# A change to a kernel

A Trainium2 kernel in raw Bass. Each change is traced through the code before it is run; then its result is given, and at the end why.

## The inputs

From the reference program:

~~~python
D_MODEL = 1024
BATCH = 1
SEQ = 128
DEPTH = 2
DEC_BATCH = 1
DEC_SEQ = 1024
PAST_LEN = 128
GRID_W = 64
NORM_EPS = 1e-6
SSD_HEADS = 8
SSD_HEAD_DIM = 64
SSD_STATE = 64
SSD_GROUPS = 2
SSD_CONV = 3
SSD_CHUNK = 64
SSD_WIDTH = SSD_HEADS * SSD_HEAD_DIM
SSD_BC = SSD_GROUPS * SSD_STATE
SSD_XBC = SSD_WIDTH + 2 * SSD_BC
SSD_IN = SSD_WIDTH + SSD_XBC + 2 * SSD_HEADS
NA_HEADS = 8
NA_HEAD_DIM = 64
NA_WIDTH = NA_HEADS * NA_HEAD_DIM
NA_IN = 3 * NA_WIDTH
NA_WIN_ROWS = 8
NA_WIN_COLS = 16
NA_SCALE = NA_HEAD_DIM ** -0.5
GLA_HEADS = 4
GLA_DK = 64
GLA_DV = 128
GLA_QK = GLA_HEADS * GLA_DK
GLA_V = GLA_HEADS * GLA_DV
GLA_RANK = 16
GLA_GATE_NORM = 16.0
HGRN_HEADS = 4
HGRN_DK = 64
HGRN_DV = 128
HGRN_QK = HGRN_HEADS * HGRN_DK
HGRN_V = HGRN_HEADS * HGRN_DV
LIN_CHUNK = 16
IN_L0 = SSD_IN + NA_IN
IN_L1 = 2 * GLA_QK + 2 * GLA_V + 2 * GLA_RANK + 3 * HGRN_QK + 2 * HGRN_V
MIX_OUT = D_MODEL
FFN_DIM = 2816
FFN_CONV = 3
kernel_name = 'hybrid_diffusion_trunk_step'
~~~

The reference program's inputs, by name, type and shape:

~~~text
x_prompt: float32 [1, 128, 1024]
x_sample: float32 [1, 1024, 1024]
cache_na_k_l0: float32 [1, 8, 128, 64]
cache_na_v_l0: float32 [1, 8, 128, 64]
state_ssd_fwd_l0: float32 [1, 8, 64, 64]
state_ssd_bwd_l0: float32 [1, 8, 64, 64]
state_gla_fwd_l1: float32 [1, 4, 64, 128]
state_gla_bwd_l1: float32 [1, 4, 64, 128]
state_hgrn_fwd_l1: float32 [1, 4, 64, 128]
state_hgrn_bwd_l1: float32 [1, 4, 64, 128]
c: float32 [1, 1024]
c_ctx: float32 [1024]
w_ada: float32 [2, 1024, 6144]
b_ada: float32 [2, 6144]
norm_w: float32 [2, 2, 1024]
ffn_w_up: float32 [2, 1024, 5632]
ffn_conv_w: float32 [2, 3, 5632]
ffn_conv_b: float32 [2, 5632]
ffn_w_down: float32 [2, 2816, 1024]
w_in_l0: float32 [1024, 2832]
w_out_l0: float32 [1024, 1024]
ssd_conv_w_l0: float32 [3, 768]
ssd_conv_b_l0: float32 [768]
ssd_dt_bias_l0: float32 [2, 8]
ssd_a_log_l0: float32 [2, 8]
ssd_d_l0: float32 [8]
ssd_norm_w_l0: float32 [512]
na_q_norm_l0: float32 [64]
na_k_norm_l0: float32 [64]
na_rpb_l0: float32 [8, 15, 31]
w_in_l1: float32 [1024, 3360]
w_out_l1: float32 [1024, 1024]
gla_wa2_l1: float32 [2, 16, 256]
gla_ba2_l1: float32 [2, 256]
gla_norm_w_l1: float32 [128]
hgrn_lb_logits: float32 [2, 2, 256]
hgrn_norm_w_l1: float32 [128]
~~~

## The kernel

This version passes the check below. Parts that the changes do not touch are left out, as marked.

~~~python
from contextlib import ExitStack
import concourse.bass as bass
from concourse import mybir
F32 = mybir.dt.float32
F32R = mybir.dt.float32r
BF16 = mybir.dt.bfloat16
I16 = mybir.dt.int16
ACT = mybir.ActivationFunctionType
ALU = mybir.AluOpType
AX = mybir.AxisListType
P = 128
D = 1024
KT = D // P
CTX = 128
LAT = 1024
TOK = CTX + LAT
NT = TOK // P
BLK = 384
NB = TOK // BLK
# ... lines 20 to 32 left out
    def sb(self, name, shape, dt=F32):
        return self.stack.enter_context(self.nc.sbuf_tensor(f"{self.tag}__{name}", shape, dt))
    def banks(self, n):
        return [self.stack.enter_context(self.nc.psum_tensor(f"{self.tag}__bank{i}", [P, 512], F32)) for i in range(n)]
    def sem(self, name, for_pool_dma=False):
        s = self.stack.enter_context(self.nc.semaphore(f"{self.tag}__{name}"))
        if not for_pool_dma:
            self.sems.append(s)
        return s
# ... lines 42 to 66 left out
        ps = s.banks(slots)
# ... lines 68 to 127 left out
def norm(nc, tag, l, which, x_t, ones, eps, mods, gains, h_hi, h_lo):
    shift = (SH1, SH2)[which]
    with Scope(nc, tag) as s:
# ... lines 131 to 135 left out
        ps = s.banks(NB)
# ... lines 137 to 139 left out
        with nc.Block() as block:
            @block.scalar
            def _(act):
# ... lines 143 to 150 left out
                for k in range(KT):
                    act.wait_ge(shifted, 2 * (k + 1))
                    act.activation(h_hi[:, k, :], h[:, k % 2, :], ACT.Copy).then_inc(hi_done, 1)
# ... lines 154 to 201 left out
def conv_ffn(nc, tag, l, d, x_t, mods, h_hi, h_lo):
    units = KT * NB
    with Scope(nc, tag) as s:
# ... lines 205 to 211 left out
        ps = s.banks(8)
# ... lines 213 to 217 left out
        def groups(eng, first, body, last=None):
# ... lines 219 to 224 left out
        with nc.Block() as block:
# ... lines 226 to 251 left out
            def _(act):
                def hi_up(t, half, wait=True):
# ... lines 254 to 256 left out
                    act.activation(up["hi"][:, half, :], up["raw"][:, half, :], ACT.Copy)\
                        .then_inc(up["hi_done"], 1)
                def hi_down(m, j, wait=True):
                    act.wait_ge(dn_arrived, 16 * (2 * m + j + 1))
                    if wait:
                        act.wait_ge(dn_mm, units * m)
                    act.activation(dn_hi[:, j, :], dn_raw[:, :], ACT.Copy).then_inc(dn_hi_done, 1)
                def evict(t, half, wait=True):
# ... lines 265 to 268 left out
                    for b in range(NB):
                        act.wait_ge(up_mm, 6 * t + 3 * half + b + 1)
                        for lo, hi, at in ((0, CTX, 1), (CTX, BLK, CTX + 2)) if b == 0 else \
                                ((b * BLK, (b + 1) * BLK, b * BLK + 2),):
                            last = act.activation(u[:, half, at:at + hi - lo],
                                                  ps[3 * half + b][:, lo - b * BLK:hi - b * BLK], ACT.Copy)
                        last.then_inc(evicted, 1)
                def gate(t, slot, group, wait):
# ... lines 277 to 279 left out
                    if wait:
                        act.wait_ge(dn_mm, units * (group - 1))
                    act.activation(g_hi[:, slot, :], ca[:, :], ACT.Copy).then_inc(g_hi_done, 1)
# ... lines 283 to 316 left out
            def _(pe):
# ... lines 318 to 330 left out
                def down(m, par, wait=True):
                    pe.wait_ge(g_lo_done, 2 * m + 2)
                    pe.wait_ge(dn_lo_done, 2 * m + 2)
                    for v in range(units):
                        k, b = divmod(v, NB)
                        if wait or v >= 2:
                            pe.wait_ge(x_added, units * m + v - 1)
# ... lines 338 to 358 left out
            def _(dve):
# ... lines 360 to 369 left out
                def taps(t, half, n, wait=True):
# ... lines 371 to 378 left out
                    for a, b, at in URANGES:
                        out = ca[:, a:b] if half == 0 else u[:, 0, at:at + b - a]
                        w = cw[:, bass.ds(t, 1), half, :].rearrange("p a n -> p (a n)")
                        if n == 0:
                            op = dve.tensor_scalar(out, u[:, half, at:at + b - a], w[:, 1:2], w[:, 3:4],
                                                   ALU.mult, ALU.add)
                        else:
                            off, tap = ((-1, 0), (1, 2))[n - 1]
                            op = dve.scalar_tensor_tensor(out, u[:, half, at + off:at + off + b - a],
                                                          w[:, tap:tap + 1], out, ALU.mult, ALU.add)
                        op.then_inc(tapped, 1)
                def product(t):
                    dve.wait_ge(silu_done, t + 1)
                    dve.wait_ge(tapped, 12 * t + 12)
                    for a, b, at in URANGES:
                        dve.tensor_tensor(ca[:, a:b], ca[:, a:b], u[:, 0, at:at + b - a], ALU.mult)\
# ... lines 395 to 399 left out
                def add_x(m, v, again):
                    k, b = divmod(v, NB)
                    dve.wait_ge(dn_mm, units * m + v + 1)
                    if again:
                        dve.wait_ge(x_added, units * (m - 1) + v + 1)
# ... lines 405 to 408 left out
                def tile(m, par, j, last_tile=False, down=True, again=True):
# ... lines 410 to 422 left out
                    for v in range(units if j == 0 and down else 0):
# ... lines 424 to 440 left out
                for v in range(units):
                    add_x(GT - 1, v, True)
TC = 256
def in_project(nc, tag, stored, w_t, w_tok, w_small, h_hi, h_lo, u_t, u_tok, u_small):
# ... lines 445 to 447 left out
    with Scope(nc, tag) as s:
# ... lines 449 to 452 left out
        ps = s.banks(8)
# ... lines 454 to 460 left out
        with nc.Block() as block:
# ... lines 462 to 484 left out
            def split_hi(act, ring, slot, n, free=None):
# ... lines 486 to 488 left out
                act.activation(ring["hi"][:, slot, :], ring["raw"][:, slot, :], ACT.Copy)\
# ... lines 490 to 495 left out
            def _(act):
                def evict_t(i, j, wait=True):
                    if wait:
                        act.wait_ge(t_stored[j], 16 * i)
                    for b in range(NB):
                        act.wait_ge(t_mm, NB * (2 * i + j) + b + 1)
                        act.activation(out_t[:, j, b * BLK:(b + 1) * BLK], ps[3 * j + b][:, 0:BLK], ACT.Copy)\
# ... lines 503 to 519 left out
                if small:
                    act.wait_ge(s_mm, 1)
                    act.activation(out_s[:, :, :], ps[0][:, 0:NT * small].rearrange("p (t n) -> p t n", n=small),
                                   ACT.Copy).then_inc(s_out, 1)
                for c in range(n_tok):
                    for i in range(NT):
# ... lines 526 to 531 left out
                        act.activation(out_tok[:, n % 2, :], ps[6 + n % 2][:, 0:TC], ACT.Copy).then_inc(k_out, 1)
# ... lines 533 to 602 left out
def out_project(nc, tag, l, w_out, y_tok, ident, x_t, mods):
    with Scope(nc, tag) as s:
        y_hi, y_lo = s.sb("y_hi", [P, KT, TOK], F32R), s.sb("y_lo", [P, KT, TOK], F32R)
        w = load_split_ring(s, "w", KT * P)
        ps = s.banks(8)
        turned, y_hi_done, y_lo_done = s.sem("turned"), s.sem("y_hi_done"), s.sem("y_lo_done")
        mm, x_added = s.sem("mm"), s.sem("x_added")
        quads = [(k, i, min(3, NT - i)) for k in range(KT) for i in range(0, NT, 3)]
        with nc.Block() as block:
# ... lines 612 to 618 left out
            def _(act):
                def split(n):
# ... lines 621 to 623 left out
                    act.activation(w["hi"][:, n % 2, :], w["raw"][:, n % 2, :], ACT.Copy).then_inc(w["hi_done"], 1)
                split(0)
                split(1)
                for n, (k, i, m) in enumerate(quads):
                    act.wait_ge(turned, n + 1)
                    act.activation(y_hi[:, k, i * P:(i + m) * P], ps[n % 2][:, 0:m * P], ACT.Copy)\
# ... lines 630 to 633 left out
            def _(pe):
                for n, (k, i, m) in enumerate(quads):
# ... lines 636 to 640 left out
                    last.then_inc(turned, 1)
# ... lines 642 to 678 left out
SSD_H, SSD_P, SSD_G = 8, 64, 2
SSD_W = SSD_H * SSD_P
HG = SSD_H // SSD_G
LIN_H, LIN_K, LIN_V = 8, 64, 128
FWD, BWD = 0, 1
def scan_steps():
    steps, seen, last = [], set(), {}
    order = [(FWD, 0), (BWD, 0)]
    for c in range(1, NT):
        order += [(FWD, c), (BWD, NT - c)]
    for n, (way, c) in enumerate(order):
        state = way if c == 0 else 2 + way
        steps.append((way, c, state, c not in seen, last.get(state)))
        seen.add(c)
        last[state] = n
# ... lines 694 to 696 left out
def conv_rows(s, nc, d_u, n_tiles, ident, cw_src, kept, turned_out, ps):
# ... lines 698 to 703 left out
    turned, copied = s.sem("turned"), s.sem("copied")
# ... lines 705 to 709 left out
    def copy_out(act, j):
        for n, (jj, i, m) in enumerate(jobs):
            if jj == j:
                act.wait_ge(turned, n + 1)
                act.activation(turned_out[j](i, m), ps[n % 2][:, 0:m * P].rearrange("p (t n) -> p t n", n=P),
                               ACT.Copy).then_inc(copied, 1)
    with nc.Block() as block:
        @block.sync
        def _(sp):
            sp.dma_start(cw[:, :, :], cw_src).then_inc(ready, 16)
            sp.wait_ge(padded, 1)
            for j in range(n_tiles):
                if j >= 2:
                    sp.wait_ge(tapped, 6 * (j - 1))
                for a, b, at in URANGES:
                    sp.dma_start(u[:, j % 2, at:at + b - a], d_u[j, :, a:b]).then_inc(arrived[j % 2], 16)
        @block.vector
        def _(dve):
            dve.memset(u[:, :, :], 0.0).then_inc(padded, 1)
            dve.wait_ge(ready, 16)
            for j in range(n_tiles):
# ... lines 731 to 733 left out
                for n in range(3):
                    if n:
                        dve.wait_ge(tapped, 6 * j + 2 * n)
                    for a, b, at in URANGES:
                        if n == 0:
                            op = dve.tensor_scalar(acc[:, j % 2, a:b], u[:, j % 2, at:at + b - a], cw[:, j, 1:2],
                                                   cw[:, j, 3:4], ALU.mult, ALU.add)
                        else:
                            off, tap = ((-1, 0), (1, 2))[n - 1]
                            op = dve.scalar_tensor_tensor(acc[:, j % 2, a:b], u[:, j % 2, at + off:at + off + b - a],
# ... lines 744 to 747 left out
        def _(act):
            for j in range(n_tiles):
                act.wait_ge(tapped, 6 * (j + 1))
                if j >= 2 and upto[j - 2]:
                    act.wait_ge(turned, upto[j - 2])
# ... lines 753 to 757 left out
        def _(pe):
            for n, (j, i, m) in enumerate(jobs):
# ... lines 760 to 765 left out
                last.then_inc(turned, 1)
def ssd(nc, tag, d, y_tok, ident, tri, ones, eps):
    steps = scan_steps()
    with Scope(nc, tag) as s:
# ... lines 770 to 776 left out
        ps = s.banks(8)
# ... lines 778 to 782 left out
        state = s.sb("state", [P, 4, HG * SSD_P])
# ... lines 784 to 797 left out
        sums_mm, diff_mm, score_mm = s.sem("sums_mm"), s.sem("diff_mm"), s.sem("score_mm")
# ... lines 799 to 801 left out
        scaled, y_step, y_done, faded, s_done = (s.sem("scaled"), s.sem("y_step"), s.sem("y_done"), s.sem("faded"),
                                                 s.sem("s_done"))
# ... lines 804 to 807 left out
        with nc.Block() as block:
            @block.sync
            def _(sp):
                sp.dma_start(dt[:, :, :, :].rearrange("p t w h -> p (t w h)"), d["u0_small"]).then_inc(dt_in, 16)
                sp.dma_start(row[:, :], d["ssd_row"]).then_inc(row_in, 16)
                sp.dma_start(state[:, 2:4, :], d["ssd_state"]).then_inc(state_in, 16)
                sp.dma_start(z[:, :, :], d["u0_tok"][:, :, 0:SSD_W].rearrange("t p n -> p t n")).then_inc(z_in, 16)
                sp.wait_ge(s_done, 2)
                sp.dma_start(d["o_ssd"], state[:, 0:2, :]).then_inc(out, 16)
                sp.wait_ge(out, 16)
            @block.scalar
            def _(act):
# ... lines 820 to 825 left out
                for n in range(n_steps):
                    act.wait_ge(sums_mm, n + 1)
                    if n >= 2:
                        act.wait_ge(s_done, n - 1)
# ... lines 830 to 877 left out
            def _(pe):
                def sums(n):
# ... lines 880 to 889 left out
                    if n >= 2:
                        pe.wait_ge(s_done, n - 1)
# ... lines 892 to 895 left out
                    last.then_inc(score_mm, 1)
# ... lines 897 to 904 left out
                def outputs(n):
                    way, c, st_, _, before = steps[n]
                    pe.wait_ge(w_done, n + 1)
                    pe.wait_ge(xdt_done, n + 1)
                    if n >= 1:
                        pe.wait_ge(y_done, n)
                    for h in range(SSD_H):
                        last = pe.matmul(ps[5][:, h * SSD_P:(h + 1) * SSD_P], w[:, n % 2, h, :],
                                         xdt[:, n % 2, h * SSD_P:(h + 1) * SSD_P], start=True, stop=True)
                    last.then_inc(intra_mm, 1)
                    if before is not None:
                        pe.wait_ge(s_done, before + 1)
                    if n >= 1:
                        pe.wait_ge(scaled, n)
                    for q in range(SSD_G):
                        rows = slice(q * SSD_P, (q + 1) * SSD_P)
                        last = pe.matmul(ps[6 + q][:, 0:256], q_t[rows, c * P:(c + 1) * P],
                                         state[rows, st_, :], start=True, stop=True)
                    last.then_inc(inter_mm, 1)
                    pe.wait_ge(xw_done, n + 1)
                    pe.wait_ge(sm_done, min(n + 2, n_steps))
                    for q in range(SSD_G):
                        rows = slice(q * SSD_P, (q + 1) * SSD_P)
                        last = pe.matmul(ps[1][rows, 256:512], k_tok[:, c, rows], xw[:, n % 2, q * 256:(q + 1) * 256],
                                         start=True, stop=True)
                    last.then_inc(state_mm, 1)
# ... lines 931 to 934 left out
                for n in range(n_steps):
                    if n + 1 < n_steps:
                        sums(n + 1)
                    outputs(n)
            @block.vector
            def _(dve):
                dve.memset(state[:, 0:2, :], 0.0).then_inc(zeroed, 1)
# ... lines 942 to 968 left out
                def weigh(n):
                    way, c, _, _, _ = steps[n]
                    dve.wait_ge(score_mm, n + 1)
# ... lines 972 to 985 left out
                def gather(n):
# ... lines 987 to 990 left out
                    if n >= 2:
                        dve.wait_ge(y_done, n - 1)
# ... lines 993 to 998 left out
                    for q in range(SSD_G):
                        rows = slice(q * SSD_P, (q + 1) * SSD_P)
                        e = e3[rows, n % 2, 2 * SSD_H + q * HG:2 * SSD_H + (q + 1) * HG]
                        sr = state[rows, st_, :].rearrange("p (h v) -> p h v", v=SSD_P)
# ... lines 1003 to 1005 left out
                    dve.tensor_tensor(state[:, st_, :], state[:, st_, :], ps[1][:, 256:512], ALU.add)\
                        .then_inc(s_done, 1)
                    dve.wait_ge(intra_mm, n + 1)
                    dve.wait_ge(scaled, n + 1)
                    if first:
                        dve.tensor_tensor(y, t1[:, n % 2, :], ps[5][:, :], ALU.add).then_inc(y_done, 1)
                    else:
# ... lines 1013 to 1016 left out
                        dve.tensor_tensor(y, y, t1[:, n % 2, :], ALU.add).then_inc(y_done, 1)
                weigh(0)
                for n in range(n_steps):
# ... lines 1020 to 1024 left out
                    before = steps[n][4]
                    if before is not None:
                        dve.wait_ge(s_done, before + 1)
                    gather(n)
                dve.wait_ge(y_done, n_steps)
# ... lines 1030 to 1042 left out
GRID_W, GRID_H = 64, LAT // 64
WIN_R, WIN_C = 8, 16
NA_H, NA_D = 8, 64
PAIRS = NA_H // 2
LOC = WIN_R * GRID_W
KEYS = LOC + CTX
def na(nc, tag, d, y_tok, ident, eps):
    units = [(r, p) for r in range(GRID_H) for p in range(PAIRS)] + [(None, h) for h in range(NA_H)]
    with Scope(nc, tag) as s:
# ... lines 1052 to 1058 left out
        ps = s.banks(8)
# ... lines 1060 to 1159 left out
        turned, copied, pv_mm, stored = s.sem("turned"), s.sem("copied"), s.sem("pv_mm"), s.sem("stored")
        n_units = len(units)
        def window(r):
            return min(max(r - WIN_R // 2, 0), GRID_H - WIN_R)
        with nc.Block() as block:
            @block.tensor
            def _(pe):
                pe.wait_ge(loaded, 96)
                def score(n):
                    r, p = units[n]
                    if n >= 2:
                        pe.wait_ge(biased, n - 1)
                    if r is None:
                        rows = slice(64 * (p % 2), 64 * (p % 2) + 64)
                        pe.matmul(ps[2 + n % 2][:, 0:CTX], q_ctx[rows, p // 2, :], k_t[rows, p // 2, 0:CTX],
                                  start=True, stop=True).then_inc(scored, 1)
                        return
                    q = q_two[:, p, r, :, :].rearrange("p e c -> p (e c)")
                    at = CTX + window(r) * GRID_W
                    pe.matmul(ps[n % 2][:, :], q, k_t[:, p, at:at + LOC], start=True, stop=True)
                    pe.matmul(ps[2 + n % 2][:, 0:CTX], q, k_old[:, p, :], start=True, stop=True).then_inc(scored, 1)
                def turn(n):
                    r, p = units[n]
# ... lines 1183 to 1188 left out
                    last.then_inc(turned, 1)
                def values(n):
                    r, p = units[n]
# ... lines 1192 to 1207 left out
                for i in range(n_units + 3):
                    if i < n_units:
                        score(i)
                    if 0 <= i - 2 < n_units:
# ... lines 1212 to 1215 left out
            def _(dve):
# ... lines 1217 to 1220 left out
                def scores(n):
                    r, p = units[n]
                    dve.wait_ge(scored, n + 1)
                    if n >= 3:
                        dve.wait_ge(turned, n - 2)
# ... lines 1226 to 1239 left out
                def weigh(n):
                    lo = 0 if units[n][0] is not None else LOC
# ... lines 1242 to 1246 left out
                for i in range(n_units + 1):
                    if i < n_units:
# ... lines 1249 to 1252 left out
            def _(act):
                def exps(n):
                    lo = 0 if units[n][0] is not None else LOC
# ... lines 1256 to 1260 left out
                def copy(n):
                    act.wait_ge(turned, n + 1)
                    if n >= 2:
                        act.wait_ge(pv_mm, n - 1)
                    if units[n][0] is not None:
                        act.activation(pt[:, n % 2, 0:4, :].rearrange("p c q -> p (c q)"), ps[4][:, :], ACT.Copy)
                    act.activation(pt[:, n % 2, 4, :], ps[5][:, 0:P], ACT.Copy).then_inc(copied, 1)
                def store(n):
                    r, p = units[n]
# ... lines 1270 to 1276 left out
                    act.activation(out, src, ACT.Copy).then_inc(stored, 1)
                for i in range(n_units + 3):
                    if i < n_units:
                        exps(i)
                    if 0 <= i - 2 < n_units:
# ... lines 1282 to 1286 left out
CH = 3
UW = CH * P
LEVELS = (64, 32, 16, 8, 4, 2, 1)
NL = len(LEVELS)
def lin_gates(nc, tag, d, ident):
    with Scope(nc, tag) as s:
# ... lines 1293 to 1302 left out
        ps = s.banks(8)
        small, arrived = s.sem("small"), s.sem("arrived")
        turned, copied, gate_mm = s.sem("turned"), s.sem("copied"), s.sem("gate_mm")
# ... lines 1306 to 1312 left out
        qs, q_in, st_q = s.sb("qs", [P, 2, TOK]), s.sem("q_in"), s.sem("st_q")
        with nc.Block() as block:
            @block.sync
            def _(sp):
# ... lines 1317 to 1321 left out
                for j in range(2):
                    sp.dma_start(qs[:, j, :], d["u1_t"][j]).then_inc(q_in, 16)
# ... lines 1324 to 1345 left out
            def _(pe):
# ... lines 1347 to 1349 left out
                last.then_inc(turned, 1)
# ... lines 1351 to 1360 left out
            def _(act):
                act.wait_ge(turned, 1)
                for i in range(3):
                    w = min(4 * P, TOK - 4 * P * i)
                    act.activation(a_t[:, 4 * P * i:4 * P * i + w], ps[i][0:2 * RANK, 0:w], ACT.Copy).then_inc(copied, 1)
# ... lines 1366 to 1370 left out
                act.wait_ge(q_in, 32)
                for j in range(2):
                    act.activation(qs[:, j, :], qs[:, j, :], ACT.Copy, scale=LIN_K ** -0.5).then_inc(q_scaled, 1)
# ... lines 1374 to 1415 left out
                for j in range(4):
                    dve.wait_ge(k_done, 4)
                    dve.tensor_scalar(x[:, j, :], x[:, j, :], 2.0 ** -63, None, ALU.max).then_inc(f_done, 1)
                for j in range(4):
                    way, tile = divmod(j, 2)
                    if j >= 2:
                        dve.wait_ge(added, j - 1)
                    for b in range(NB):
                        c = slice(b * BLK, (b + 1) * BLK)
                        dve.wait_ge(gate_mm, 3 * j + b + 1)
                        dve.wait_ge(abs_done, 3 * j + b + 1)
                        dve.tensor_scalar(neg[:, j % 2, c], ps[3 + b][:, 0:BLK], vec[:, way, tile, 0:1], 0.0,
                                          ALU.add, ALU.min).then_inc(neg_done, 1)
                    dve.wait_ge(log_done, j + 1)
                    dve.wait_ge(neg_done, 3 * j + 3)
                    dve.tensor_tensor(neg[:, j % 2, :], neg[:, j % 2, :], log1[:, j % 2, :], ALU.subtract)\
                        .then_inc(added, 1)
                    dve.wait_ge(added, j + 1)
                    if j >= 2:
                        dve.wait_ge(st_g[j % 2], 16)
                    dve.tensor_scalar(g[:, j % 2, :], neg[:, j % 2, :], 1.0 / 16, None, ALU.mult).then_inc(g_done, 1)
def lin_units():
    out = []
    for pair in range(LIN_PAIRS):
        for way in range(2):
            for n in range(NT // CH):
                c0 = CH * n if way == FWD else NT - CH * (n + 1)
                out.append((pair, way, 2 * pair + way, c0, n))
    return out
def linear_scans(nc, tag, d, y_tok, ident):
    units = lin_units()
    n_units = len(units)
    per_item = NT // CH
    half = P // 2
    pieces = 3
    per_piece = (NL + 2) // pieces
    def piece(j):
        return (2 + j) // per_piece
    with Scope(nc, tag) as s:
        q, k, g = s.sb("q", [P, 2, TOK]), s.sb("k", [P, 2, TOK]), s.sb("g", [P, 2, TOK])
        v = s.sb("v", [P, 2, NT, 2 * LIN_V])
        reset = s.sb("reset", [P, TOK], BF16)
        run = s.sb("run", [P, 2, TOK])
        f = s.sb("f", [P, 2, NL + 2, UW])
        qz = s.sb("qz", [P, 2, NL, CH, 2, half])
        kq = s.sb("kq", [P, UW])
# ... lines 1462 to 1467 stand in the diff
        mask = s.sb("mask", [P, 2, NL, half], I16)
        ps = s.banks(8)
        masks_in = s.sem("masks_in")
        arrived = [s.sem("arrived0"), s.sem("arrived1")]
        kept = [s.sem("kept0"), s.sem("kept1")]
        zeroed, ran, inclusive, z_done = s.sem("zeroed"), s.sem("ran"), s.sem("inclusive"), s.sem("z_done")
        short, reset_done, sel_done = s.sem("short"), s.sem("reset_done"), s.sem("sel_done")
# ... lines 1475 to 1481 stand in the diff
            sp.wait_ge(s_done, CH * (per_item * it + (1 if way == FWD else per_item)))
            sp.dma_start(d["o_lin"][it], state[:, a, NT, :]).then_inc(kept[a], 16)
        def blocks(ap, size):
            return ap.rearrange("p (b w) -> p b w", w=2 * size)
        def by_tile(ap, size, lo):
            return ap.rearrange("p (c b w) -> p c b w", c=CH, w=2 * size)[:, :, :, lo:lo + size]
        def rows_of(h):
            return slice(half * h, half * (h + 1))
        def q_row(way):
            return 0 if way == FWD else 1
        with nc.Block() as block:
            @block.sync
            def _(sp):
                sp.dma_start(mask[:, :, :, :], d["lin_mask"]).then_inc(masks_in, 16)
                sp.wait_ge(zeroed, 1)
                for it in range(2 * LIN_PAIRS):
                    pair, way = divmod(it, 2)
                    a = it % 2
                    if it >= 2:
                        sp.wait_ge(y_done, 2 * per_item * (it - 1))
                        sp.wait_ge(kept[a], 16 * (it // 2))
                    sp.dma_start(g[:, a, :], d["lin_g"][it]).then_inc(arrived[a], 16)
                    sp.dma_start(q[:, a, :], d["lin_q"][pair] if pair < 2 else d["u1_t"][2 + pair])\
                        .then_inc(arrived[a], 16)
                    sp.dma_start(k[:, a, :], d["u1_t"][2 + pair] if pair < 2 else d["lin_k"][it - 4])\
                        .then_inc(arrived[a], 16)
                    at = 2 * pair * LIN_V + (512 if pair >= 2 else 0)
                    sp.dma_start(v[:, a, :, :], d["u1_tok"][:, :, at:at + 2 * LIN_V].rearrange("t p n -> p t n"))\
                        .then_inc(arrived[a], 16)
                    sp.dma_start(state[:, a, 1 if way == FWD else NT - 1, :], d["lin_state"][it])\
                        .then_inc(arrived[a], 16)
                    if it >= 1:
                        keep(sp, it - 1)
                keep(sp, 2 * LIN_PAIRS - 1)
                for a in range(2):
                    sp.wait_ge(kept[a], 16 * LIN_PAIRS)
            @block.gpsimd
            def _(pool):
                pool.memset(state[:, :, 0, :], 0.0).then_inc(zeroed, 1)
                def level(n, j):
                    _, way, it, c0, _ = units[n]
                    size = LEVELS[j]
                    xb = blocks(run[:, it % 2, c0 * P:(c0 + CH) * P], size)
                    ob = blocks(f[:, n % 2, 2 + j, :], size)
                    mid = size - 1 if way == FWD else size
                    ref = xb[:, :, mid:mid + 1].to_broadcast([P, UW // (2 * size), size])
                    pool.tensor_tensor(ob[:, :, size:2 * size], xb[:, :, size:2 * size], ref, ALU.subtract)
                    return pool.tensor_tensor(ob[:, :, 0:size], ref, xb[:, :, 0:size], ALU.subtract)
                def free(n, p):
                    if n >= 2:
                        pool.wait_ge(score_mm, NL * (n - 2) + per_piece * (p + 1) - 2)
                def against_state(n):
                    _, way, it, c0, first = units[n]
                    cols = slice(c0 * P, (c0 + CH) * P)
                    xb = blocks(run[:, it % 2, cols], half)
                    gb = blocks(g[:, it % 2, cols], half)
                    out = blocks(f[:, n % 2, 1, :], half)
                    last = xb[:, :, P - 1:P].to_broadcast([P, CH, P])
                    instr = pool.tensor_tensor(out, last, xb, ALU.subtract)
                    if way == BWD:
                        own = gb[:, :, P - 1:P].to_broadcast([P, CH, P])
                        instr.then_inc(short, 1)
                        pool.wait_ge(short, it // 2 * per_item + first + 1)
                        pool.tensor_tensor(out, out, own, ALU.add)
                for n, (pair, way, it, c0, _) in enumerate(units):
                    a, r = it % 2, n % 2
                    cols = slice(c0 * P, (c0 + CH) * P)
                    pool.wait_ge(ran, it + 1)
                    free(n, 0)
# ... lines 1551 to 1557 stand in the diff
                    for j in range(1, NL):
                        if piece(j) != 1:
                            break
# ... lines 1561 to 1571 stand in the diff
                    for j in range(NL):
                        if piece(j) == 2:
                            last = level(n, j)
                    last.then_inc(expo, 1)
            @block.scalar
            def _(act):
                def factors(n, p):
                    _, way, it, c0, _ = units[n]
                    r = n % 2
                    act.wait_ge(expo, pieces * n + p + 1)
                    if p == 0:
                        if n >= 2:
                            act.wait_ge(ends, n - 1)
                            act.wait_ge(q_done, n - 1)
                        act.activation(f[:, r, 0, :], run[:, it % 2, c0 * P:(c0 + CH) * P], ACT.Exp)
                        rows = slice(1, per_piece)
                    else:
# ... lines 1589 to 1602 stand in the diff
                                                  scale=dot[:, c, h:h + 1])
                    last.then_inc(diag, 1)
                def copy_k(n):
                    act.wait_ge(turned, n + 1)
                    if n >= 1:
                        act.wait_ge(gain_mm, n)
                    act.activation(k_tok[:, :], ps[6][:, 0:UW], ACT.Copy).then_inc(k_copied, 1)
# ... lines 1610 to 1617 stand in the diff
                                .then_inc(y_done, 1)
                for p in range(pieces):
# ... lines 1620 to 1627 stand in the diff
                    if n >= 1:
                        take(n - 1)
                    if n + 1 < n_units:
                        factors(n + 1, 2)
            @block.tensor
            def _(pe):
                pe.wait_ge(masks_in, 16)
                pe.wait_ge(z_done, 4)
                pe.wait_ge(sel_done, 3)
                def turn(n):
                    pe.wait_ge(ends, n + 1)
                    if n >= 1:
# ... lines 1640 to 1648 stand in the diff
                def adds(n):
                    pair, way, it, c0, _ = units[n]
                    pe.wait_ge(k_copied, n + 1)
                    pe.wait_ge(arrived[it % 2], 80 * (it // 2 + 1))
                    if n >= 1:
                        pe.wait_ge(s_done, CH * n)
                    for c in range(CH):
                        for h in range(2):
                            last = pe.matmul(ps[7][rows_of(h), c * P:(c + 1) * P],
                                             k_tok[:, c * P + half * h:c * P + half * (h + 1)],
                                             v[:, it % 2, c0 + c, h * LIN_V:(h + 1) * LIN_V], start=True, stop=True)
                    last.then_inc(gain_mm, 1)
# ... lines 1661 to 1699 stand in the diff
                dve.wait_ge(zeroed, 1)
                dve.memset(sel[:, :], 0.0).then_inc(sel_done, 1)
                dve.memset(reset[:, :], 1.0).then_inc(reset_done, 1)
                dve.wait_ge(sel_done, 1)
                for h in range(2):
                    dve.memset(sel[rows_of(h), h:h + 1], 1.0).then_inc(sel_done, 1)
                dve.wait_ge(reset_done, 1)
                dve.memset(reset[:, 0:TOK:P], 0.0).then_inc(reset_done, 1)
                dve.wait_ge(reset_done, 2)
                def sums(it):
                    a, way = it % 2, it % 2
                    dve.wait_ge(arrived[a], 80 * (it // 2 + 1))
                    if it >= 2:
                        dve.wait_ge(fact, pieces * per_item * (it - 1))
                    dve.tensor_tensor_scan(run[:, a, :], reset[:, :], g[:, a, :], 0.0, ALU.mult, ALU.add)\
                        .then_inc(ran if way == FWD else inclusive, 1)
                    if way == BWD:
                        dve.wait_ge(inclusive, it // 2 + 1)
                        dve.tensor_tensor(run[:, a, :], run[:, a, :], g[:, a, :], ALU.subtract).then_inc(ran, 1)
                def mix(n, j):
                    pair, way, it, c0, _ = units[n]
                    size, r, a = LEVELS[j], n % 2, it % 2
                    cols = slice(c0 * P, (c0 + CH) * P)
                    dve.wait_ge(fact, pieces * n + piece(j) + 1)
                    if n >= 2:
                        dve.wait_ge(score_mm, NL * (n - 2) + j + 1)
                    late, early = (size, 0) if way == FWD else (0, size)
                    for h in range(2):
                        rows = rows_of(h)
                        dve.tensor_tensor(qz[rows, r, j, :, h, :].rearrange("p c (b w) -> p c b w", w=size),
                                          by_tile(q[rows, a, cols], size, late),
                                          by_tile(f[rows, r, 2 + j, :], size, late), ALU.mult)
                    kf = by_tile(f[:, r, 2 + j, :], size, early)
                    dve.tensor_tensor(kf, by_tile(k[:, a, cols], size, early), kf, ALU.mult).then_inc(mixed, 1)
                def q_ins(n):
# ... lines 1735 to 1741 stand in the diff
                                                 f[rows_of(h), n % 2, q_row(way), :], ALU.mult)
                    last.then_inc(q_done, 1)
                def pick(n, j):
                    way, m, size = units[n][1], NL * n + j, LEVELS[j]
                    dve.wait_ge(score_mm, m + 1)
                    if j == 0:
                        dve.wait_ge(diag, n + 1)
                    else:
                        dve.wait_ge(picked, m)
                    late = size if way == FWD else 0
                    out = att[:, n % 2, :, :, :].rearrange("p c h (b w) -> p (c h) b w", w=2 * size)
# ... lines 1753 to 1783 stand in the diff
                                .then_inc(y_done, 1)
                sums(0)
                for h in range(2):
                    dve.memset(q_in[rows_of(1 - h), :, h, :], 0.0).then_inc(z_done, 1)
                    dve.memset(qz[rows_of(1 - h), :, :, :, h, :], 0.0).then_inc(z_done, 1)
                for j in range(NL):
                    mix(0, j)
                q_ins(0)
                for n in range(n_units + 1):
                    if n < n_units:
                        if n % per_item == per_item - 2 and n // per_item + 1 < 2 * LIN_PAIRS:
                            sums(n // per_item + 1)
                        for j in range(NL):
                            if n + 1 < n_units:
                                mix(n + 1, j)
                            pick(n, j)
                        states(n)
                        if n + 1 < n_units:
                            q_ins(n + 1)
                    if n >= 1:
                        take(n - 1)
def lin_finish(nc, tag, d, y_tok, eps):
    with Scope(nc, tag) as s:
        gate = s.sb("gate", [P, 3, D])
        norm_w = s.sb("norm_w", [P, D])
        sq = s.sb("sq", [P, 2, D])
        ss, root, inv = s.sb("ss", [P, NT, LIN_H]), s.sb("root", [P, NT, LIN_H]), s.sb("inv", [P, NT, LIN_H])
        w_in, arrived = s.sem("w_in"), [s.sem(f"arrived{i}") for i in range(3)]
        squared, summed, rooted, inverted = s.sem("squared"), s.sem("summed"), s.sem("rooted"), s.sem("inverted")
        active, weighed, normed, done = s.sem("active"), s.sem("weighed"), s.sem("normed"), s.sem("done")
        with nc.Block() as block:
            @block.sync
            def _(sp):
                sp.dma_start(norm_w[:, :], d["lin_norm"]).then_inc(w_in, 16)
                for c in range(NT):
                    if c >= 3:
                        sp.wait_ge(done, c - 2)
                    for half in range(2):
                        sp.dma_start(gate[:, c % 3, half * 512:(half + 1) * 512],
                                     d["u1_tok"][c, :, half * D + 512:half * D + D]).then_inc(arrived[c % 3], 16)
            @block.scalar
            def _(act):
                for c in range(NT):
                    if c >= 2:
                        act.wait_ge(summed, c - 1)
                    act.activation(sq[:, c % 2, :], y_tok[:, c, :], ACT.Square).then_inc(squared, 1)
                act.wait_ge(summed, NT)
                act.activation(root[:, :, :], ss[:, :, :], ACT.Sqrt, bias=eps[:, 0:1], scale=1.0 / LIN_V)\
                    .then_inc(rooted, 1)
                for c in range(NT):
                    act.wait_ge(arrived[c % 3], 32 * (c // 3 + 1))
# ... lines 1835 to 1843 left out
            def _(dve):
                for c in range(NT):
                    dve.wait_ge(squared, c + 1)
                    dve.tensor_reduce(ss[:, c, :], sq[:, c % 2, :].rearrange("p (h v) -> p h v", v=LIN_V), AX.X,
# ... lines 1848 to 1851 left out
                for c in range(NT):
                    y = y_tok[:, c, :]
                    yh = y.rearrange("p (h v) -> p h v", v=LIN_V)
                    dve.tensor_tensor(yh, yh, bcast(inv[:, c, :], LIN_V), ALU.mult).then_inc(normed, 1)
# ... lines 1856 to 2009 left out
~~~

## The check

Each version is built for the chip and then run in the instruction-level simulator with its race detector on. The run must end, and the outputs must be finite and agree with the reference within bounds. A version can fail by a data race, a semaphore race, a deadlock, NaN or inf, wrong values, a read of memory that it has not written, or a refusal by the build. The simulator fills memory that was never written with NaN and refuses most reads of bytes that still belong to an earlier tile.

## Change 1, to the kernel above

~~~diff
--- before.py
+++ after.py
@@ -1462,6 +1462,7 @@
         q_in, k_end = s.sb("q_in", [P, 2, 2, UW]), s.sb("k_end", [P, UW])
         k_tok = s.sb("k_tok", [P, UW])
         sel = s.sb("sel", [P, 2])
+        decay = s.sb("decay", [P, 2, CH])
         dot = s.sb("dot", [P, CH, 2])
         att = s.sb("att", [P, 2, CH, 2, P])
         state = s.sb("state", [P, 2, NT + 2, LIN_V])
@@ -1475,7 +1476,7 @@
         expo, fact, mixed, ends = s.sem("expo"), s.sem("fact"), s.sem("mixed"), s.sem("ends")
         turned, k_copied, gain_mm, s_done = s.sem("turned"), s.sem("k_copied"), s.sem("gain_mm"), s.sem("s_done")
         q_done = s.sem("q_done")
-        dot_mm, dotted, diag = s.sem("dot_mm"), s.sem("dotted"), s.sem("diag")
+        dotted, diag = s.sem("dotted"), s.sem("diag")
         score_mm, picked, out_mm, y_done = s.sem("score_mm"), s.sem("picked"), s.sem("out_mm"), s.sem("y_done")
         def keep(sp, it):
             a, way = it % 2, it % 2
@@ -1551,7 +1552,6 @@
                     if n >= 2:
                         pool.wait_ge(ends, n - 1)
                         pool.wait_ge(q_done, n - 1)
-                        pool.wait_ge(s_done, CH * (n - 1))
                     against_state(n)
                     level(n, 0).then_inc(expo, 1)
                     free(n, 1)
@@ -1561,11 +1561,13 @@
                         last = level(n, j)
                     last.then_inc(expo, 1)
                     if n >= 1:
-                        pool.wait_ge(dot_mm, n)
+                        pool.wait_ge(turned, n)
                     pool.tensor_tensor(kq[:, :], q[:, a, cols], k[:, a, cols], ALU.mult)
                     pool.wait_ge(fact, pieces * n + 1)
-                    if n >= 1:
-                        pool.wait_ge(turned, n)
+                    if n >= 2:
+                        pool.wait_ge(s_done, CH * (n - 1))
+                    at = P - 1 if way == FWD else 0
+                    pool.tensor_copy(decay[:, r, :], f[:, r, q_row(way), at:UW:P])
                     pool.tensor_tensor(k_end[:, :], k[:, a, cols], f[:, r, 1 - q_row(way), :], ALU.mult)\
                         .then_inc(ends, 1)
                     free(n, 2)
@@ -1589,14 +1591,14 @@
                         rows = slice(p * per_piece, (p + 1) * per_piece)
                     act.activation(f[:, r, rows, :], f[:, r, rows, :], ACT.Exp).then_inc(fact, 1)
                 def diagonals(n):
-                    act.wait_ge(dot_mm, n + 1)
+                    act.wait_ge(turned, n + 1)
                     if n >= 1:
                         act.wait_ge(diag, n)
-                    act.activation(dot[:, :, :], ps[3][:, 0:2 * CH].rearrange("p (c h) -> p c h", h=2), ACT.Copy)\
+                    act.activation(dot[:, :, :], ps[6][:, UW:UW + 2 * CH].rearrange("p (c h) -> p c h", h=2), ACT.Copy)\
                         .then_inc(dotted, 1)
                     act.wait_ge(dotted, n + 1)
                     if n >= 2:
-                        act.wait_ge(out_mm, n - 1)
+                        act.wait_ge(out_mm, 2 * (n - 1))
                     for c in range(CH):
                         for h in range(2):
                             last = act.activation(att[:, n % 2, c, h, :], ident[:, :], ACT.Copy,
@@ -1610,8 +1612,8 @@
                 def take(n):
                     pair, way, it, c0, _ = units[n]
                     if way == FWD:
-                        act.wait_ge(out_mm, n + 1)
                         for h in range(2):
+                            act.wait_ge(out_mm, 2 * n + h + 1)
                             col = slice((2 * pair + h) * LIN_V, (2 * pair + h + 1) * LIN_V)
                             act.activation(y_tok[:, c0:c0 + CH, col],
                                            ps[4 + h][:, 0:UW].rearrange("p (a t) -> p a t", t=P), ACT.Copy)\
@@ -1620,8 +1622,8 @@
                     factors(0, p)
                 for n in range(n_units + 1):
                     if n < n_units:
+                        copy_k(n)
                         diagonals(n)
-                        copy_k(n)
                     if n + 1 < n_units:
                         factors(n + 1, 0)
                         factors(n + 1, 1)
@@ -1640,9 +1642,8 @@
                         pe.wait_ge(dotted, n)
                         pe.wait_ge(k_copied, n)
                     for c in range(CH):
-                        last = pe.matmul(ps[3][:, 2 * c:2 * c + 2], kq[:, c * P:(c + 1) * P], sel[:, :],
+                        pe.matmul(ps[6][:, UW + 2 * c:UW + 2 * c + 2], kq[:, c * P:(c + 1) * P], sel[:, :],
                                          start=True, stop=True)
-                    last.then_inc(dot_mm, 1)
                     for c in range(CH):
                         last = pe.transpose(ps[6][:, c * P:(c + 1) * P], k_end[:, c * P:(c + 1) * P], ident[:, :])
                     last.then_inc(turned, 1)
@@ -1661,39 +1662,39 @@
                 def score(n, j):
                     m = NL * n + j
                     pe.wait_ge(mixed, m + 1)
-                    if m >= 3:
-                        pe.wait_ge(picked, m - 2)
+                    if m >= 4:
+                        pe.wait_ge(picked, m - 3)
                     for c in range(CH):
-                        last = pe.matmul(ps[m % 3][:, c * P:(c + 1) * P], f[:, n % 2, 2 + j, c * P:(c + 1) * P],
+                        last = pe.matmul(ps[m % 4][:, c * P:(c + 1) * P], f[:, n % 2, 2 + j, c * P:(c + 1) * P],
                                          qz[:, n % 2, j, c, :, :].rearrange("p h t -> p (h t)"),
                                          start=True, stop=True)
                     last.then_inc(score_mm, 1)
-                def outputs(n):
+                def outputs(n, h):
                     pair, way, it, c0, _ = units[n]
                     pe.wait_ge(picked, NL * (n + 1))
                     pe.wait_ge(q_done, n + 1)
                     pe.wait_ge(s_done, CH * (n + 1))
                     if n >= 1:
-                        pe.wait_ge(y_done, 2 * n)
-                    for h in range(2):
-                        for c in range(CH):
-                            out = ps[4 + h][:, c * P:(c + 1) * P]
-                            pe.matmul(out, att[:, n % 2, c, h, :],
-                                      v[:, it % 2, c0 + c, h * LIN_V:(h + 1) * LIN_V], start=True, stop=False)
-                            last = pe.matmul(out, q_in[:, n % 2, h, c * P:(c + 1) * P],
-                                             state[:, it % 2, c0 + c, :], start=False, stop=True)
+                        pe.wait_ge(y_done, 2 * n + h - 1)
+                    for c in range(CH):
+                        out = ps[4 + h][:, c * P:(c + 1) * P]
+                        pe.matmul(out, att[:, n % 2, c, h, :],
+                                  v[:, it % 2, c0 + c, h * LIN_V:(h + 1) * LIN_V], start=True, stop=False)
+                        last = pe.matmul(out, q_in[:, n % 2, h, c * P:(c + 1) * P],
+                                         state[:, it % 2, c0 + c, :], start=False, stop=True)
                     last.then_inc(out_mm, 1)
                 for n in range(n_units + 1):
                     if n < n_units:
                         turn(n)
-                        for j in range(3):
+                        for j in range(NL):
                             score(n, j)
-                        adds(n)
-                    if n >= 1:
-                        outputs(n - 1)
-                    if n < n_units:
-                        for j in range(3, NL):
-                            score(n, j)
+                            if j == 2:
+                                adds(n)
+                            if n >= 1 and j in (3, 5):
+                                outputs(n - 1, (j - 3) // 2)
+                    else:
+                        for h in range(2):
+                            outputs(n - 1, h)
             @block.vector
             def _(dve):
                 dve.wait_ge(masks_in, 16)
@@ -1735,7 +1736,7 @@
                     pair, way, it, c0, _ = units[n]
                     dve.wait_ge(fact, pieces * n + 1)
                     if n >= 2:
-                        dve.wait_ge(out_mm, n - 1)
+                        dve.wait_ge(out_mm, 2 * (n - 1))
                     for h in range(2):
                         last = dve.tensor_tensor(q_in[rows_of(h), n % 2, h, :],
                                                  q[rows_of(h), it % 2, c0 * P:(c0 + CH) * P],
@@ -1753,31 +1754,29 @@
                     msk = mask[:, way, j, :].rearrange("p (a b w) -> p a b w", a=1, w=size)
                     dve.copy_predicated(out[:, :, :, late:late + size],
                                         msk.to_broadcast([P, 2 * CH, half // size, size]),
-                                        ps[m % 3][:, 0:UW].rearrange("p (a b w) -> p a b w", a=2 * CH, w=size))\
+                                        ps[m % 4][:, 0:UW].rearrange("p (a b w) -> p a b w", a=2 * CH, w=size))\
                         .then_inc(picked, 1)
                 def states(n):
                     pair, way, it, c0, _ = units[n]
                     a = it % 2
                     dve.wait_ge(gain_mm, n + 1)
-                    dve.wait_ge(fact, pieces * n + 1)
                     for i in range(CH):
                         c = c0 + i if way == FWD else c0 + CH - 1 - i
                         src = 0 if c == 0 else c
                         dst = NT if c == 0 else (c + 1 if way == FWD else c - 1)
                         if c == (NT - 1 if way == FWD else 1):
                             dst = NT + 1
-                        at = (c - c0) * P + (P - 1 if way == FWD else 0)
                         if CH * n + i:
                             dve.wait_ge(s_done, CH * n + i)
                         dve.scalar_tensor_tensor(state[:, a, dst, :], state[:, a, src, :],
-                                                 f[:, n % 2, q_row(way), at:at + 1],
+                                                 decay[:, n % 2, c - c0:c - c0 + 1],
                                                  ps[7][:, (c - c0) * P:(c - c0 + 1) * P], ALU.mult, ALU.add)\
                             .then_inc(s_done, 1)
                 def take(n):
                     pair, way, it, c0, _ = units[n]
                     if way == BWD:
-                        dve.wait_ge(out_mm, n + 1)
                         for h in range(2):
+                            dve.wait_ge(out_mm, 2 * n + h + 1)
                             col = slice((2 * pair + h) * LIN_V, (2 * pair + h + 1) * LIN_V)
                             y = y_tok[:, c0:c0 + CH, col]
                             dve.tensor_tensor(y, y, ps[4 + h][:, 0:UW].rearrange("p (a t) -> p a t", t=P), ALU.add)\
~~~

### Trace

1. The hunks in order.
- New `decay` [P, 2, CH] in SBUF. Semaphore `dot_mm` is dropped.
- Pool: the `s_done` wait moves from before `against_state` to before a new copy into `decay`. The kq wait becomes `turned`.
- ACT `diagonals`: reads ps[6] columns 384 to 389 instead of ps[3], and counts `out_mm` in twos.
- ACT `take`: waits per half. `copy_k` now precedes `diagonals`.
- PE `turn`: dot products go to ps[6]. `score` rotates over four banks. `outputs` is split by h and placed after scores 3 and 5.
- DVE: `q_ins`, `pick`, `states` and `take` follow these changes.

2. Is `decay` written before it is read, with the right bytes? `f[:, r, q_row(way), at:UW:P]` gives columns 127, 255, 383 (FWD) or 0, 128, 256 (BWD): three elements, matching CH, and the same columns the old `at` named. The copy follows `fact, pieces * n + 1` and precedes the k_end multiply that increments `ends`. `states(n)` waits `gain_mm, n + 1`, and the chain back is adds(n), `k_copied`, `turned`, `ends, n + 1`. Slot reuse: unit 2 waits `s_done` 3, which is all of states(0). Operands are fp32 SBUF, legal on Pool, and the space is 24 bytes per partition.

3. Removed waits around f rows 0 and 1: who still reads the old values? `states` no longer does. The remaining readers are Pool's k_end and `decay` copies (covered by `ends, n - 1`) and `q_ins` (covered by `q_done, n - 1`). Both waits remain before `against_state` and in `factors` at p == 0. `states` drops its `fact` wait but no longer reads f.

4. kq: the matmuls of turn(n-1) precede its transposes. The Trainium skill's TensorE page says matmuls start and complete in program order, so `turned, n` covers both readers.

5. Bank 6: columns 0 to 383 hold the transposes, 384 to 389 the dots, inside 512. Each is complete alone, so a cleared written-bit harms nothing. ACT reads after `turned`; PE returns only after `dotted, n` and `k_copied, n`. No other engine reads the bank.

6. Scores: m = 4 reuses bank 0 and waits `picked` 1, that is pick 0. m = 52 waits 49, that is pick 48. Bank 3 no longer holds dots, so the rotation is clean.

7. `out_mm` is now two per unit. `diagonals(n)` and `q_ins(n)` wait 2(n-1), both halves of unit n-2. At n = 2 that is 2. Right.

8. Deadlock? In PE trip n, score(n,4) needs `picked` 7n+1, pick(n,0), which needs mix(n+1,0) and factors(n+1,0). Those precede ACT's take(n-1). mix(n+1,4) needs factors(n+1,2), after ACT take(n-1), which needs outputs(n-1,1) after score(n,5), i.e. `picked` 7n+2. DVE reaches pick(n,1) before mix(n+1,4). No cycle. On the last trip, `else` runs both halves with all picks done.

9. `y_done` is incremented by ACT for FWD units and DVE for BWD units. Previously outputs(n) waited `y_done, 2 * n`, so no increment of unit n could precede one of unit n-1. Now outputs(n,0) waits only 2n-1. Can take(n, 0) then run before take(n-1, 1)? Where both units are on one engine, queue order settles it. The seams need tracing.

10. Seam FWD to BWD, units 2 and 3. outputs(3,0) comes in PE trip 4, after adds(4), which waits `k_copied` 5. copy_k(4) follows ACT's take(2) in the FIFO of ScalarE. So both increments of unit 2 precede outputs(3,0), and also DVE's read of `y_tok` in take(3). Ordered.

11. Seam BWD to FWD, units 5 and 6. DVE runs take(5) at the end of its trip 6, after states(6) and q_ins(7). outputs(6,0) in PE trip 7 needs:
- `s_done` 21 and `q_done` 7;
- `picked` 49 and, through score(7,3), `mixed` 53;
- `y_done` 11.
The first four come from DVE instructions before take(5); the last is only take(5, 0). Nothing names take(5, 1).

12. Does ACT's side add an order before its take(6)? Its trip 7 runs copy_k(7), diagonals(7), factors(8,0) and factors(8,1). These need `out_mm` 12, `q_done` 7, and Pool's `expo` 26 with `score_mm` 46. None comes from DVE after take(5, 0). Then `out_mm` 13, from outputs(6,0), releases take(6, 0). So ACT's increment and DVE's take(5, 1) increment are unordered, and either may bring `y_done` from 11 to 12.

13. Which waits stand at 12? PE's outputs(6,1) follows score(7,5), with `picked` 51, i.e. pick(7,1), behind take(5, 1) in DVE's FIFO. Bank 5 is therefore safe. SP's wait for it = 3 is `sp.wait_ge(y_done, 2 * per_item * (it - 1))` = 12. SP's other wait, `kept[1]` 16, is its own store. So take(6, 0) can meet SP's wait in place of take(5, 1). The same holds at the later BWD to FWD seams.

14. Does the early release corrupt data? take(5, 1) reads bank 5 and `y_tok`, not q, k, g, v or state. outputs(5,1) precedes outputs(6,0) on PE, so the slot's readers are finished. Values should stay right; the fault is in the semaphore alone.

15. Weighing. Data, banks, slots and progress close. What stays open is the `y_done` wait of 12 on SP, which increments from two unordered engines can meet; the old `2 * n` wait excluded that. The usual timing has DVE's second take follow its first directly, so a check tied to the observed order could miss it, but with semaphore races checked the forecast is a semaphore race.

Verdict before the run: it fails with a semaphore race (chance of passing: 32 in 100).

### Result

The version failed with a semaphore race.

~~~text
SemaphoreRace: Activation (I-17491) increments semaphore 160:lin__y_done from 12 to 13 and is not ordered after SP (I-16583)'s wait for it >= 12, which can be met by DVE (I-20162) (incremented it to 12) and also by this update: on hardware the wait may pass after either.
~~~

## Trying a fix

Steps 11 to 13 found this. Activation (I-17491), 12 to 13, is take(6, 0); SP (I-16583) is the it = 3 wait for 12; DVE (I-20162) is take(5, 1). outputs(6, 0) must wait for 12 at such seams, instead of 11.

~~~diff
--- before.py
+++ after.py
@@ -1676,5 +1676,5 @@
                     pe.wait_ge(s_done, CH * (n + 1))
                     if n >= 1:
-                        pe.wait_ge(y_done, 2 * n + h - 1)
+                        pe.wait_ge(y_done, 2 * n + (h - 1 if n % per_item else 0))
                     for c in range(CH):
                         out = ps[4 + h][:, c * P:(c + 1) * P]
~~~

At every third unit both halves now wait for 2n, so take(6, 0) follows DVE's increment to 12 through PE and out_mm. Inside an item one engine makes all increments, so 2n-1 stays safe. No cycle arises: take(5, 1) needs only PE trip 6, while the wait stands in trip 7. The remaining risk is a fault hidden behind this one, in the decay copy or the bank moves, which recounted clean. Chance of passing: 88 in 100.

The patched version passed the check.

The patched version passed, in the simulator and not on a chip, and no second fault showed. The patch cures the fault. Its `n % per_item` test gives up the early bank 4 start at each BWD to FWD seam. At a FWD to BWD seam it gives up nothing, since by step 10 both increments of the unit before already precede outputs(3, 0). "outputs(6, 0) must wait for 12" is too strong: a `y_done` wait of 12 on ACT before take(6, 0) would also order it.

## Why change 1 failed

The message reports that ACT's increment could meet SP's wait for 12 in place of DVE's, and that it is not ordered after that wait. In this version it is not ordered after DVE's increment to 12 either. An uncounted increment is safe once it is ordered after the wait or after the counted increments. The old `pe.wait_ge(y_done, 2 * n)` gave the second kind of order at every unit. On a chip, harm is doubtful: from the code, every unit 5 reader of slot 1 of q, k, g, v and state precedes outputs(6, 0), in PE's queue or through the waits that PE makes before it, and SP's own store from state is covered by its `kept[1]` wait.

The trace in hindsight. Steps 9, 11 and 13 decided it, and their counts stand when recounted, as do step 8's `picked` 7n+1 and step 12's `score_mm` 46. Step 13's remark on the later BWD to FWD seams holds for SP's waits of 24 and 36. The failing run settles step 15's doubt: the check flags the race although DVE's increment came first. The patched version's pass agrees with steps 2 to 8 on data, banks and progress. Step 14's harmlessness was not tested by either run.

To carry over. When a wait on a semaphore incremented by two engines is loosened by even one count, check every other waiter on it at the hand-over between the engines: two unordered increments may meet the same threshold.
